# A change to a kernel

A Trainium2 kernel in raw Bass. Each change is traced through the code before it is run; then its result is given, and at the end why.

## The inputs

From the reference program:

~~~python
D_MODEL = 1024
BATCH = 1
SEQ = 1024
DEPTH = 2
N_MEM = 256
HEAD_DIM = 64
FOX_HEADS = 8
RET_HEADS = 4
MEM_HEADS = 4
FOX_W = FOX_HEADS * HEAD_DIM
RET_W = RET_HEADS * HEAD_DIM
MEM_W = MEM_HEADS * HEAD_DIM
D_MIX = FOX_W + RET_W + MEM_W
Q_BLOCK = 128
RET_CHUNK = 128
ROPE_BASE = 10000.0
EPS = 1e-6
SPLIT_SIZES = [FOX_W, FOX_W, FOX_W, FOX_W, FOX_HEADS, RET_W, RET_W, RET_W, RET_W, MEM_W, MEM_W]
D_IN = sum(SPLIT_SIZES)
SPLIT_OFFSETS = [int(o) for o in np.cumsum(SPLIT_SIZES)[:-1]]
kernel_name = "hybrid_fox_retnet_memxattn_trunk"
_drawn_inputs = setup_inputs
def setup_inputs(seed: int = 0) -> dict:
    key = jax.random.key(seed)
    ks = jax.random.split(key, 10)
    f32 = jnp.float32
    x = jax.random.normal(ks[0], (BATCH, SEQ, D_MODEL), f32)
    mem = jax.random.normal(ks[1], (BATCH, N_MEM, D_MODEL), f32)
    w_in = jax.random.normal(ks[2], (DEPTH, D_MODEL, D_IN), f32) * D_MODEL ** -0.5
    b_f = jnp.linspace(1.0, 5.0, FOX_HEADS, dtype=f32)[None, :] + 0.1 * jax.random.normal(ks[3], (DEPTH, FOX_HEADS), f32)
    w_out = jax.random.normal(ks[4], (DEPTH, D_MIX, D_MODEL), f32) * D_MIX ** -0.5
    w_mem_kv = jax.random.normal(ks[5], (DEPTH, D_MODEL, 2 * MEM_W), f32) * D_MODEL ** -0.5
    pre_norm = 1.0 + 0.02 * jax.random.normal(ks[6], (DEPTH, D_MODEL), f32)
    post_norm = 1.0 + 0.02 * jax.random.normal(ks[7], (DEPTH, D_MODEL), f32)
    mem_norm = 1.0 + 0.02 * jax.random.normal(ks[8], (DEPTH, D_MODEL), f32)
    return {"x": x, "mem": mem, "w_in": w_in, "b_f": b_f, "w_out": w_out,
            "w_mem_kv": w_mem_kv, "pre_norm": pre_norm, "post_norm": post_norm,
            "mem_norm": mem_norm}
def setup_inputs(seed=0):
    import zlib
    import numpy as np
    out = dict(_drawn_inputs(seed))
    spreads = {}
    factors = {'mem_norm': 8.0}
    for name, (base, spread) in spreads.items():
        noise = np.random.default_rng([zlib.crc32(name.encode()), seed]).standard_normal(out[name].shape)
        drawn = base * np.exp(spread * noise) if base else spread * noise
        out[name] = __import__('jax').numpy.asarray(drawn.astype(out[name].dtype))
    for name, factor in factors.items():
        out[name] = (out[name] * factor).astype(out[name].dtype)
    return out
~~~

## The kernel

This version passes the check below. Parts that the changes do not touch are left out, as marked.

~~~python
from contextlib import ExitStack
import concourse.bass as bass
from concourse import mybir
F32 = mybir.dt.float32
F16 = mybir.dt.float16
BF16 = mybir.dt.bfloat16
I32 = mybir.dt.int32
ALU = mybir.AluOpType
ACT = mybir.ActivationFunctionType
AX = mybir.AxisListType
RMAX = bass.bass_isa.ReduceOp.max
P = 128
D = 1024
S = 1024
DEPTH = 2
HD = 64
N_MEM = 256
FOX, RET, MEM = 8, 4, 4
EPS = 1e-6
ND = D // P
NT = S // P
NMT = N_MEM // P
HALF = S // 512
FOX_W, RET_W, MEM_W = FOX * HD, RET * HD, MEM * HD
# ... lines 25 to 30 left out
MKV, FFRQ, RKRV, RZ, MQ, MZ, FQ, FK, FV, FZ, WO0, WO1 = range(12)
G_PRE, G_MEM, G_ONE = range(3)
CHUNKS = [(2 * MEM_W, 0, G_MEM), (FOX + RET_W, C_FF, G_PRE), (2 * RET_W, C_RK, G_PRE), (RET_W, C_RZ, G_PRE),
# ... lines 34 to 38 left out
PJ = {}
N_PJ = 0
for _n, _c in _USES:
    PJ[_n] = N_PJ
    N_PJ += _c
assert N_PJ % 2 == 0
TR_NORM = 0
TR_RET = TR_NORM + 2 * (NMT + NT)
TR_F = TR_RET + 2 * NT
TR_ATT = TR_F + 2
ITEMS = [(0, h, t, NMT) for h in range(MEM) for t in range(NT)] + \
# ... lines 50 to 52 left out
ITEM_TR = []
# ... lines 54 to 57 left out
TR_Y = _u
N_TR = TR_Y + 2 * NT
assert N_TR % 2 == 0 and N_IT % 2 == 0
CR = 2
# ... lines 62 to 79 left out
N_SS = NMT + 2 * NT
def build(nc, x, mem, w_in, b_f, w_out, w_mkv, g_pre, g_post, g_mem, tables, out):
    ctx = ExitStack()
    with ctx:
        def sb(name, shape, dt=F32):
            return ctx.enter_context(nc.sbuf_tensor(name, shape, dt))
        def sem(name):
            return ctx.enter_context(nc.semaphore(name))
        hT = sb("hT", [P, 2, ND, S], F16)
        stage = sb("stage", [P, ND, 512])
# ... lines 90 to 99 stand in the diff
        gcol = sb("gcol", [P, 3, ND])
        gabs = sb("gabs", [P, 3, ND])
        bfb = sb("bfb", [P, FOX])
        rmax = sb("rmax", [P, ND])
        pmax = sb("pmax", [P, 1])
        amax = sb("amax", [P, 1])
        sval = sb("sval", [P, NCH])
        unsc = sb("unsc", [P, NCH])
        gs = sb("gs", [P, 2, ND])
        ssq = sb("ssq", [P, N_SS])
        msq = sb("msq", [P, N_SS])
        rstd = sb("rstd", [P, N_SS])
        negh = sb("negh", [P, 4])
        ones1 = sb("ones1", [P, 1])
        gss = sb("gss", [P, NT, 4])
        gms = sb("gms", [P, NT, 4])
        gnr = sb("gnr", [P, NT, 4])
        sc2 = sb("sc2", [P, 2, 3])
        mx = sb("mx", [P, 4])
        nm = sb("nm", [P, 4])
        rs = sb("rs", [P, 2, NT])
        rec = sb("rec", [P, 2, NT])
        ymax = sb("ymax", [P, NT])
# ... lines 123 to 136 stand in the diff
        rv = words(5120, 512).rearrange("p (a n) -> p a n", a=2)
        rot = words(5632, 512).rearrange("p (a n) -> p a n", a=2)
        qkT = words(6144, 2048, HD).rearrange("p (a b n) -> p a b n", a=2, b=2)
        aT = words(8192, 1024).rearrange("p (a n) -> p a n", a=2)
        rcr = words(9216, 256)
        rsq = words(9472, 256)
        junk = words(9728, 1024)
        state = words(10752, 512, HD).rearrange("p (a n) -> p a n", a=2)
        ro = words(11264, 512).rearrange("p (a n) -> p a n", a=2)
        rst = words(11776, 256, HD)
# ... lines 147 to 157 stand in the diff
        tr = ctx.enter_context(nc.psum_tensor("tr", [P, 2, 512], F32))
        sp = ctx.enter_context(nc.psum_tensor("sp", [P, 2, S], F32))
        ret_a, ret_o, ret_kv = sp[:, 0, 0:512], sp[:, 0, 512:1024], sp[0:HD, 1, 0:256]
        cdram = nc.dram_tensor("c_rows", (FOX, S), F32, kind="Internal").ap()
        held = sem("held")
        tab_in = sem("tab_in")
# ... lines 164 to 170 stand in the diff
        c_out = sem("c_out")
        cb_in = [sem("cb_in0"), sem("cb_in1")]
        consts = sem("consts")
# ... lines 174 to 179 left out
        ss_ok = sem("ss_ok")
        rstd_ok = sem("rstd_ok")
        xh_ok = sem("xh_ok")
        pj_full = sem("pj_full")
        pj_hi = sem("pj_hi")
        pj_free = sem("pj_free")
        silu_ok = sem("silu_ok")
        tr_full = sem("tr_full")
        tr_hi = sem("tr_hi")
        tr_free = sem("tr_free")
# ... lines 190 to 210 left out
        out_ok = sem("out_ok")
        w_views = {}
        def chunk_src(l, c):
            width, c0, _ = CHUNKS[c]
            w = w_mkv if c == MKV else (w_out if c >= WO0 else w_in)
            return w.rearrange("l (p t) n -> l p t n", p=P)[l, :, :, c0:c0 + width]
# ... lines 217 to 222 stand in the diff
            def load_w(l, c):
                q.wait_ge(w_ok, l * NCH + c + 1)
                q.sem_inc(held, 1)
                q.dma_start(stage[:, :, 0:CHUNKS[c][0]], chunk_src(l, c)).then_inc(w_in_sb, 16)
            def spread(l, u, dst, k_like, head0, s0, n):
                slot = NAT_AT[u] % 2
                q.wait_ge(pj_free, l * N_PJ + u + 1 + CR)
                for b in range(2):
                    rows = slice(HD * b, HD * b + HD)
                    hi, lo = pt[rows, slot, 0, 0:n], pt[rows, slot, 1, 0:n]
                    h = head0 + b
                    if k_like:
                        for a, part in ((0, hi), (1, lo)):
                            for r in range(2):
                                q.dma_start(dst[HD * r:HD * r + HD, h, a, s0:s0 + n], part).then_inc(stk_in[slot], 16)
# ... lines 238 to 254 stand in the diff
                load_w(l, RZ)
                load_w(l, MQ)
                load_w(l, MZ)
# ... lines 258 to 273 left out
                for h in range(2, FOX):
                    q.wait_ge(s_free, l * N_IT + N_MI + NT * (h - 1) + CR)
                    q.dma_start(cb[:, h % 2, :], cdram[h].partition_broadcast(P)).then_inc(cb_in[h % 2], 16)
                q.wait_ge(s_free, l * N_IT + N_IT + CR)
# ... lines 278 to 290 stand in the diff
            q.wait_ge(c_out, 16 * DEPTH)
        @block.gpsimd
        def _(pool):
# ... lines 294 to 303 left out
            def chunk_max(l, c):
                pool.wait_ge(amax_p, l * NCH + c + 1)
                pool.sem_inc(held, 1)
                pool.partition_all_reduce(amax[:], pmax[:], P, RMAX).then_inc(amax_a, 1)
            def inv_rms(l, j):
                pool.wait_ge(ss_ok, l * N_SS + j + 1)
                pool.sem_inc(held, 1)
                pool.tensor_scalar(msq[:, j:j + 1], ssq[:, j:j + 1], 1.0 / D, EPS, ALU.mult, ALU.add)
                pool.drain()
                pool.tensor_tensor(rstd[:, j:j + 1], msq[:, j:j + 1], negh[:, 0:1], ALU.pow).then_inc(rstd_ok, 1)
            pool.wait_ge(consts, 1)
            with pool.Fori(0, DEPTH) as l:
# ... lines 316 to 322 left out
                for s in range(NT):
                    pool.wait_ge(gss_ok, l * NT + s + 1)
                    pool.sem_inc(held, 1)
# ... lines 326 to 333 left out
        def _(act):
            def prep(l, c, k):
                if not 3 <= k <= 6:
                    return
                width, slot = CHUNKS[c][0], c % 2
                if k == 3:
                    act.wait_ge(w_scale, l * NCH + c + 1)
                    if c >= 2:
                        act.wait_ge(pj_full, l * N_FULL + n_full(LAST[c - 2] + 1))
                for dt in (2 * (k - 3), 2 * (k - 3) + 1):
                    last = act.activation(wp[:, slot, 0, dt, 0:width], stage[:, dt, 0:width], ACT.Copy,
                                          scale=gs[:, slot, dt:dt + 1])
                last.then_inc(w_hi, 1)
            def split_hi(l, u, dst, n):
                act.wait_ge(pj_full, l * N_FULL + n_full(u) + 1)
# ... lines 349 to 351 left out
                act.activation(dst, pj[:, u % 2, 0:n], ACT.Copy).then_inc(pj_hi, 1)
            def tr_split_hi(l, u, dst, shape_t):
                act.wait_ge(tr_full, l * N_TR + u + 1)
                n = shape_t * P
                src = tr[:, u % 2, 0:n]
                if len(dst.shape) == 3:
                    src = src.rearrange("p (t n) -> p t n", t=shape_t)
                act.activation(dst, src, ACT.Copy).then_inc(tr_hi, 1)
            def silu(l, u, c, width):
                act.wait_ge(pj_full, l * N_FULL + n_full(u) + 1)
                act.activation(tp[:, u % 2, 0:width], pj[:, u % 2, 0:width], ACT.Silu,
                               scale=unsc[:, c:c + 1]).then_inc(silu_ok, 1)
            def attend(l, i0, n_items):
                for i in range(i0, i0 + n_items + 1):
# ... lines 366 to 372 stand in the diff
                        j = i - 1
                        nk = ITEMS[j][3]
                        if j - 2 >= i0:
                            act.wait_ge(pv_done, l * N_IT + j - 1)
                        for b, u in enumerate(ITEM_TR[j]):
                            w = min(4, nk - 4 * b)
# ... lines 379 to 408 stand in the diff
                        split_hi(l, u, pt[:, NAT_AT[u] % 2, 0, 0:N_MEM], N_MEM)
                    else:
                        split_hi(l, u, mvs[:, 0, i - 2, :], MEM_W)
                    prep(l, FFRQ, 2 * i)
                    prep(l, FFRQ, 2 * i + 1)
                for k in range(NT):
                    prep(l, RKRV, k)
                for k in range(NT):
                    prep(l, RZ, k)
                act.wait_ge(fa_ok, l + 1)
                act.activation(fabs[:], fabs[:], ACT.Exp, scale=-1.0).then_inc(fe_ok, 1)
                act.wait_ge(fe_ok, l + 1)
                act.activation(fabs[:], fabs[:], ACT.Ln, bias=1.0).then_inc(fl_ok, 1)
# ... lines 422 to 445 left out
                for s in range(NT + 1):
# ... lines 447 to 449 left out
                    if s >= 1:
                        for b in range(2):
                            tr_split_hi(l, TR_Y + 2 * (s - 1) + b, hT[:, 0, 4 * b:4 * b + 4, (s - 1) * P:s * P], 4)
                for s in range(NT):
                    prep(l, WO1, s)
                for s in range(NT):
                    j = NMT + NT + s
                    act.wait_ge(o_ok, l * NT + s + 1)
                    act.wait_ge(ss_ok, l * N_SS + j)
                    act.activation(words(8192, 1024), ost[:, s, :], ACT.Square,
                                   accum_out=ssq[:, j:j + 1]).then_inc(ss_ok, 1)
        @block.tensor
# ... lines 462 to 475 stand in the diff
                    for a, b in ((0, 0), (0, 1), (1, 0)):
                        last = pe.matmul(pj[:, u % 2, 0:n], wp[:, c % 2, a, dt, e0:e0 + P],
                                         rhs[:, b, dt, s0:s0 + n],
                                         start=(dt == 0 and a + b == 0), stop=(dt == ND - 1 and a == 1))
                last.then_inc(pj_full, 1)
            def chunk_ready(l, c):
                pe.wait_ge(w_ok, l * NCH + c + 2)
            def transposes(l, u, srcs, rows=P):
                pe.wait_ge(tr_free, l * N_TR + u + 1)
                if rows != P:
                    pe.sem_inc(held, 1)
                for k, src in enumerate(srcs):
                    last = pe.transpose(tr[0:rows, u % 2, k * P:k * P + P], src, ident)
                last.then_inc(tr_full, 1)
            def ret_out(l, s):
# ... lines 491 to 495 left out
                for h in range(RET):
                    e = slice(h * HD, h * HD + HD)
                    last = pe.matmul(ret_o[:, e], aT[:, r, h * P:h * P + P], rv[:, r, e], start=True, stop=True)
                if s > 0:
                    for h in range(RET):
                        e = slice(h * HD, h * HD + HD)
                        last = pe.matmul(ret_o[:, 256 + h * HD:256 + h * HD + HD], qkT[:, r, 0, h * P:h * P + P],
                                         state[:, r, e], start=True, stop=True)
                last.then_inc(ro_full, 1)
            def ret_transposes(l, s):
                pe.wait_ge(kr_ok, l * NT + s + 1)
                transposes(l, TR_RET + 2 * s, [qr[:, s, h * HD:h * HD + HD] for h in range(RET)], HD)
                transposes(l, TR_RET + 2 * s + 1, [kr[:, s % 2, h * HD:h * HD + HD] for h in range(RET)], HD)
            def ret_scores(l, s):
                r = s % 2
                pe.wait_ge(tr_free, l * N_TR + TR_RET + 2 * s + 2 + CR)
                for h in range(RET):
                    last = pe.matmul(ret_a[:, h * P:h * P + P], qkT[:, r, 1, h * P:h * P + P],
                                     qkT[:, r, 0, h * P:h * P + P], start=True, stop=True)
                last.then_inc(ra_full, 1)
                if s > 0:
                    pe.wait_ge(state_ok, l * NT + s)
                for h in range(RET):
                    e = slice(h * HD, h * HD + HD)
                    last = pe.matmul(ret_kv[:, e], kz[:, r, e], rv[:, r, e], start=True, stop=True)
                last.then_inc(rkv_full, 1)
            def item_scores(l, i):
                kind, h, t, nk = ITEMS[i]
                pe.wait_ge(s_free, l * N_IT + i + 1)
                q = (qst if kind else mqst)[:, h, t * P:t * P + P]
                k = kst if kind else mkst
                for a in range(0, nk * P, 512):
                    n = min(512, nk * P - a)
                    o = sp[:, i % 2, a:a + n]
                    diag = kind and a + n == nk * P
                    pe.matmul(o, q, k[:, h, 0, a:a + n], start=True, stop=False)
                    last = pe.matmul(o, q, k[:, h, 1, a:a + n], start=False, stop=not diag)
                    if diag:
                        last = pe.matmul(sp[:, i % 2, a + n - P:a + n], ident_b, mask_b, start=False, stop=True)
                last.then_inc(s_full, 1)
            def item_transposes(l, i):
# ... lines 537 to 543 stand in the diff
                if t == 0:
                    open_unit(l, u)
                pe.wait_ge(tr_free, l * N_TR + ITEM_TR[i][-1] + 1 + CR)
                v = fvs if kind else mvs
                o = pj[:, u % 2, t * HD:t * HD + HD]
                e = slice(h * HD, h * HD + HD)
                for k in range(nk):
                    for a, b in ((0, 0), (0, 1), (1, 0)):
                        last = pe.matmul(o, pt[:, i % 2, a, k * P:k * P + P], v[:, b, k, e],
                                         start=(k == 0 and a + b == 0), stop=(k == nk - 1 and a == 1))
# ... lines 554 to 566 stand in the diff
                for j in range(NMT + NT):
# ... lines 568 to 574 stand in the diff
                    cols_unit(l, PJ["mk"] + i, MKV, memT, i * P, 0, N_MEM)
                for i in range(NMT):
                    rows_unit(l, PJ["mv"] + i, MKV, memT, i, MEM_W, MEM_W)
                chunk_ready(l, FFRQ)
                for s in range(NT):
                    rows_unit(l, PJ["ffrq"] + s, FFRQ, hT, s, 0, FOX + RET_W)
# ... lines 581 to 591 stand in the diff
                    transposes(l, TR_F + b, [fcol[:, s, :] for s in range(4 * b, 4 * b + 4)], FOX)
                chunk_ready(l, RZ)
                for s in range(NT):
                    rows_unit(l, PJ["rz"] + s, RZ, hT, s, 0, RET_W)
                chunk_ready(l, MQ)
                for i in range(4):
                    cols_unit(l, PJ["mq"] + i, MQ, hT, (i // 2) * P, 512 * (i % 2), 512)
# ... lines 599 to 626 left out
                pe.wait_ge(tr_free, l * N_TR + N_TR + CR)
# ... lines 628 to 633 left out
        def _(dve):
            def prep(l, c, k):
                width, _, g = CHUNKS[c]
                slot = c % 2
                if k < 2:
                    if k == 0:
                        dve.wait_ge(w_in_sb, l * 16 * NCH + 16 * c + 16)
                    dve.tensor_reduce(rmax[:, 4 * k:4 * k + 4], stage[:, 4 * k:4 * k + 4, 0:width], AX.X, ALU.max,
                                      apply_absolute_value=True)
                if k == 1:
                    dve.drain()
                    dve.tensor_tensor(rmax[:], rmax[:], gabs[:, g, :], ALU.mult)
                    dve.drain()
                    dve.tensor_reduce(pmax[:], rmax[:], AX.X, ALU.max).then_inc(amax_p, 1)
                if k == 2:
                    dve.wait_ge(amax_a, l * NCH + c + 1)
                    dve.tensor_scalar(amax[:], amax[:], 2.0 ** -30, None, ALU.max)
                    dve.drain()
                    power_of_two(sval[:, c:c + 1], unsc[:, c:c + 1], amax[:])
                    dve.tensor_scalar(gs[:, slot, :], gcol[:, g, :], sval[:, c:c + 1], None,
                                      ALU.mult).then_inc(w_scale, 1)
                if 3 <= k <= 6:
                    if k == 3:
                        dve.drain()
                    dve.wait_ge(w_hi, l * 4 * NCH + 4 * c + k - 2)
                    for dt in (2 * (k - 3), 2 * (k - 3) + 1):
                        last = dve.scalar_tensor_tensor(wp[:, slot, 1, dt, 0:width], stage[:, dt, 0:width],
                                                        gs[:, slot, dt:dt + 1], wp[:, slot, 0, dt, 0:width],
                                                        ALU.mult, ALU.subtract)
                    if k == 6:
                        last.then_inc(w_ok, 1)
# ... lines 665 to 672 left out
            def tr_split_lo(l, u, hi, lo, w):
                dve.wait_ge(tr_hi, l * N_HI + n_hi(u) + 1)
                src = tr[:, u % 2, 0:w * P]
                if len(hi.shape) == 3:
                    src = src.rearrange("p (t n) -> p t n", t=w)
                dve.tensor_tensor(lo, src, hi, ALU.subtract).then_inc(tr_free, 1)
            def gate(l, u, z, s, c0, width):
                dve.wait_ge(silu_ok, l * N_Z + z + 1)
                yv = y[:, s, c0:c0 + width]
                dve.tensor_tensor(yv, yv, tp[:, u % 2, 0:width], ALU.mult).then_inc(pj_free, 1)
            def rotary(src, dst, scale):
# ... lines 684 to 686 left out
                last = dve.scalar_tensor_tensor(rot[:, 1, :].rearrange("p (h j) -> p h j", j=32), s8, scale, sin_now,
                                                ALU.mult, ALU.mult)
                return last
            def rotary_sum(dst):
                t1 = rot[:, 0, :].rearrange("p (h two j) -> p h two j", two=2, j=32)
                t2 = rot[:, 1, :].rearrange("p (h two j) -> p h two j", two=2, j=32)
                d = dst.rearrange("p (h two j) -> p h two j", two=2, j=32)
                dve.tensor_tensor(d[:, :, 0, :], t1[:, :, 0, :], t2[:, :, 1, :], ALU.subtract)
                return dve.tensor_tensor(d[:, :, 1, :], t1[:, :, 1, :], t2[:, :, 0, :], ALU.add)
            def heads(ap):
                return ap.rearrange("p (h e) -> p h e", h=RET)
            def over_head(col, n=P):
                return col.unsqueeze(2).to_broadcast([n, RET, HD])
            def item_max(l, i, i0):
# ... lines 701 to 713 stand in the diff
                                  ALU.mult).then_inc(nm_ok, 1)
            def head_out(l, i):
                kind, h, t, nk = ITEMS[i]
                u = (PJ["fo"] if kind else PJ["mo"]) + h
                c = FV if kind else MKV
                c0 = (0 if kind else FOX_W + RET_W) + h * HD
                r = h % 2
                dve.wait_ge(pv_done, l * N_IT + i + 1)
                dve.reciprocal(rec[:, r, :], rs[:, r, :])
                dve.drain()
                dve.tensor_scalar(rec[:, r, :], rec[:, r, :], unsc[:, c:c + 1], None, ALU.mult)
                dve.drain()
                dve.tensor_tensor(y[:, :, c0:c0 + HD], pj[:, u % 2, :].rearrange("p (t e) -> p t e", t=NT),
# ... lines 727 to 744 stand in the diff
                                  ALU.mult, ALU.mult)
                dve.tensor_scalar(sc2[:, kind, 2:3], sval[:, cq:cq + 1], sval[:, ck:ck + 1], -(HD ** 0.5),
                                  ALU.mult, ALU.mult)
                dve.drain()
                dve.tensor_scalar(sc2[:, kind, 1:2], sc2[:, kind, 0:1], -1.0, None, ALU.mult)
                dve.drain()
            dve.wait_ge(consts, 1)
            dve.sem_inc(pj_free, CR)
# ... lines 753 to 776 stand in the diff
                        split_lo(l, i, pt[:, sl, 0, 0:N_MEM], pt[:, sl, 1, 0:N_MEM], N_MEM)
                    else:
# ... lines 779 to 784 stand in the diff
                    dve.wait_ge(pj_full, l * N_FULL + n_full(u) + 1)
                    cos_now = cos_t[:, 32 * s:32 * s + 32].unsqueeze(1).to_broadcast([P, 2 * RET, 32])
                    sin_now = sin_t[:, 32 * s:32 * s + 32].unsqueeze(1).to_broadcast([P, 2 * RET, 32])
                    dve.scalar_tensor_tensor(fcol[:, s, :], pj[:, u % 2, 0:FOX], unsc[:, FFRQ:FFRQ + 1], bfb[:],
                                             ALU.mult, ALU.add)
                    rotary(pj[:, u % 2, FOX:FOX + RET_W], None, unsc[:, FFRQ:FFRQ + 1]).then_inc(pj_free, 1)
                    dve.drain()
                    rotary_sum(qr[:, s, :])
                    prep(l, RKRV, s)
                dve.drain()
                dve.scalar_tensor_tensor(fabs[:], fcol[:], -1.0, fcol[:], ALU.mult, ALU.max).then_inc(fa_ok, 1)
# ... lines 796 to 801 stand in the diff
                        dve.wait_ge(ro_full, l * NT + n + 1)
                        if n == 0:
                            dve.tensor_copy(ro[:, r, :], ret_o[:, 0:256]).then_inc(ro_free, 1)
                        else:
                            dve.tensor_tensor(heads(rcr), heads(ret_o[:, 256:512]), over_head(xi_c), ALU.mult)
                            dve.drain()
                            dve.tensor_tensor(ro[:, r, :], ret_o[:, 0:256], rcr, ALU.add).then_inc(ro_free, 1)
# ... lines 809 to 811 left out
                        dve.tensor_reduce(gss[:, n, :], heads(rsq), AX.X, ALU.add).then_inc(gss_ok, 1)
                    if s < NT:
# ... lines 814 to 816 left out
                        dve.wait_ge(pj_full, l * N_FULL + n_full(u) + 1)
# ... lines 818 to 825 left out
                        dve.tensor_tensor(heads(kz[:, r, :]), heads(kr[:, r, :]), over_head(zeta_c),
                                          ALU.mult).then_inc(kr_ok, 1)
                    if s >= 3:
                        n = s - 3
                        dve.wait_ge(gnr_ok, l * NT + n + 1)
                        dve.tensor_tensor(heads(y[:, n, FOX_W:FOX_W + RET_W]), heads(ro[:, n % 2, :]),
                                          over_head(gnr[:, n, :]), ALU.mult)
# ... lines 833 to 842 stand in the diff
                        if n == 0:
                            dve.tensor_copy(state[:, 1, :], ret_kv).then_inc(state_ok, 1)
                        else:
                            dve.tensor_tensor(heads(rst), heads(state[:, r, :]), over_head(dc_c[0:HD, :], HD),
                                              ALU.mult)
                            dve.drain()
                            dve.tensor_tensor(state[:, 1 - r, :], rst, ret_kv, ALU.add).then_inc(state_ok, 1)
                    if s < NT:
                        prep(l, RZ, s)
                dve.wait_ge(fl_ok, l + 1)
                dve.scalar_tensor_tensor(fcol[:], fcol[:], 0.0, fabs[:], ALU.min, ALU.subtract).then_inc(lf_ok, 1)
                for b in range(2):
                    u = TR_F + b
                    dve.wait_ge(tr_full, l * N_TR + u + 1)
                    dve.tensor_tensor_scan(crow[:, 512 * b:512 * b + 512],
                                           ones1[0:FOX, :].to_broadcast([FOX, 512]), tr[0:FOX, u % 2, :],
                                           crow[:, 511:512] if b else 0.0, ALU.mult, ALU.add).then_inc(tr_free, 1)
# ... lines 860 to 889 left out
                for s in range(NT + 1):
# ... lines 891 to 901 left out
                    if s >= 1:
                        for b in range(2):
                            cs = slice((s - 1) * P, s * P)
# ... lines 905 to 908 left out
                for s in range(NT):
                    u = PJ["wo0"] + s
                    dve.wait_ge(pj_full, l * N_FULL + n_full(u) + 1)
# ... lines 912 to 917 left out
                for s in range(NT + 1):
                    if s < NT:
                        u = PJ["wo1"] + s
                        dve.wait_ge(pj_full, l * N_FULL + n_full(u) + 1)
                        dve.tensor_scalar(ost[:, s, 512:1024], pj[:, u % 2, :], fo[:, 1, s:s + 1], None,
                                          ALU.mult).then_inc(pj_free, 1)
                        dve.drain().then_inc(o_ok, 1)
                    if s >= 1:
                        n = s - 1
                        j = NMT + NT + n
                        dve.wait_ge(rstd_ok, l * N_SS + j + 1)
                        dve.scalar_tensor_tensor(ost[:, n, :], ost[:, n, :], rstd[:, j:j + 1], gpost, ALU.mult,
# ... lines 930 to 937 stand in the diff
def shape_tables():
    import numpy as np
    half = HD // 2
    freqs = (np.float32(10000.0) ** (-np.arange(half, dtype=np.float32) / np.float32(half))).astype(np.float32)
    ang = np.arange(S, dtype=np.float32)[:, None] * freqs[None, :]
    to_rows = lambda a: a.reshape(NT, P, half).transpose(1, 0, 2).reshape(P, NT * half)
    lg = np.log(1.0 - 2.0 ** (-5.0 - np.arange(RET, dtype=np.float64)))
    idx = np.arange(P, dtype=np.float64)
    diff = idx[None, :] - idx[:, None]
    decay = np.where(diff >= 0, np.exp(lg[:, None, None] * np.maximum(diff, 0)), 0.0)
# ... lines 948 to 955 stand in the diff
    import concourse.bacc as _bacc
    from concourse import mybir as _mybir
# ... lines 958 to 960 left out
    feed = [(n, _np.ascontiguousarray(inputs[n])) for n in _INS] + [("tables", shape_tables())]
# ... lines 962 to 968 left out
~~~

## The check

Each version is built for the chip and then run in the instruction-level simulator with its race detector on. The run must end, and the outputs must be finite and agree with the reference within bounds. A version can fail by a data race, a semaphore race, a deadlock, NaN or inf, wrong values, a read of memory that it has not written, or a refusal by the build. The simulator fills memory that was never written with NaN and refuses most reads of bytes that still belong to an earlier tile. The race detector takes semaphore waits and drains, with what follows from them, as order. Queue order serves between TensorE's matmuls and transposes, except in the row-tile case below; on another engine it does not order a compute instruction's write after an earlier compute instruction's read, whatever the distance. It also counts as data races, when nothing orders them, two engines on one PSUM bank and 32-partition quadrant, reads included; two matmuls from different row tiles of one tiling mode into one bank and quadrant; and two Pool instructions in which different Q7 cores both read or both write the same 16 partitions, the cores being counted from each operand's start partition. A wait on an engine's compute instruction covers its earlier compute instructions. Most reads of SBUF or PSUM bytes last written under another tensor's name are refused, padding included.

## Change 1, to the kernel above

~~~diff
--- before.py
+++ after.py
@@ -90,10 +90,10 @@
         wp = sb("wp", [P, 2, 2, ND, 512], F16)
         y = sb("y", [P, NT, D])
         cb = sb("cb", [P, 2, S])
-        tp = sb("tp", [P, 2, S])
+        tp = sb("tp", [P, 3, S])
         pt = sb("pt", [P, 2, 2, S], F16)
         region = sb("region", [P, 16384])
-        tab = sb("tab", [P, 1164])
+        tab = sb("tab", [P, 140])
         msk = sb("msk", [P, 2, P], BF16)
         fcol = sb("fcol", [P, NT, FOX])
         fabs = sb("fabs", [P, NT, FOX])
@@ -123,14 +123,16 @@
         ysc = sb("ysc", [P, NT])
         yun = sb("yun", [P, NT])
         fo = sb("fo", [P, 2, NT])
-        cos_t, sin_t = tab[:, 0:256], tab[:, 256:512]
-        decay_t = tab[:, 512:1024]
-        zeta_c, xi_c, dc_c = tab[:, 1024:1028], tab[:, 1028:1032], tab[:, 1032:1036]
-        ident = tab[:, 1036:1164]
+        zeta_c, xi_c, dc_c = tab[:, 0:4], tab[:, 4:8], tab[:, 8:12]
+        ident = tab[:, 12:140]
         ident_b, mask_b = msk[:, 0, :], msk[:, 1, :]
         def words(a, n, rows=P):
             return region[0:rows, a:a + n]
-        memT = words(0, 2048).bitcast(F16).rearrange("p (a t n) -> p a t n", a=2, t=ND)
+        xin = words(0, 8192).rearrange("p (t n) -> p t n", t=NT)
+        memin = words(14336, 2048).rearrange("p (t n) -> p t n", t=NMT)
+        rtab = words(0, 1024)
+        cos_t, sin_t, decay_t = rtab[:, 0:256], rtab[:, 256:512], rtab[:, 512:1024]
+        memT = words(12288, 2048).bitcast(F16).rearrange("p (a t n) -> p a t n", a=2, t=ND)
         qr = words(2048, 2048).rearrange("p (t n) -> p t n", t=NT)
         kr = words(4096, 512).rearrange("p (a n) -> p a n", a=2)
         kz = words(4608, 512).rearrange("p (a n) -> p a n", a=2)
@@ -147,11 +149,11 @@
         crow = words(8192, 1024, FOX)
         mqst = words(13056, 2048).bitcast(F16).rearrange("p (h n) -> p h n", h=MEM)
         mkst = words(15104, 1024).bitcast(F16).rearrange("p (h a n) -> p h a n", h=MEM, a=2)
-        mvs = words(12032, 512).bitcast(F16).rearrange("p (a t n) -> p a t n", a=2, t=NMT)
+        mvs = words(9728, 512).bitcast(F16).rearrange("p (a t n) -> p a t n", a=2, t=NMT)
         qst = words(0, 4096).bitcast(F16).rearrange("p (h n) -> p h n", h=FOX)
         kst = words(4096, 8192).bitcast(F16).rearrange("p (h a n) -> p h a n", h=FOX, a=2)
         fvs = words(12288, 4096).bitcast(F16).rearrange("p (a t n) -> p a t n", a=2, t=NT)
-        ost = words(0, 8192).rearrange("p (t n) -> p t n", t=NT)
+        ost = xin
         gpost = cb[:, 0, :]
         mzero = cb[:, 0, 0:N_MEM]
         pj = ctx.enter_context(nc.psum_tensor("pj", [P, 2, 512], F32))
@@ -164,7 +166,9 @@
         w_in_sb = sem("w_in_sb")
         g_in = sem("g_in")
         gp_in = sem("gp_in")
-        xt_in = [sem("xt_in0"), sem("xt_in1")]
+        x_in = [sem(f"x_in{s}") for s in range(NT)]
+        mem_in = sem("mem_in")
+        rtab_in = sem("rtab_in")
         xr_in = [sem("xr_in0"), sem("xr_in1")]
         st_out = [sem("st_out0"), sem("st_out1")]
         stk_in = [sem("stk_in0"), sem("stk_in1")]
@@ -217,6 +221,11 @@
         x_rows = x.rearrange("b (t p) d -> (b t) p d", p=P)
         mem_rows = mem.rearrange("b (t p) d -> (b t) p d", p=P)
         out_rows = out.rearrange("b (t p) d -> (b t) p d", p=P)
+        def norm_rows(j):
+            return xin[:, j, :] if j < NT else memin[:, j - NT, :]
+        def norm_dst(j):
+            t = j if j < NT else j - NT
+            return (hT if j < NT else memT), slice(t * P, t * P + P)
         block = ctx.enter_context(nc.Block())
         @block.sync
         def _(q):
@@ -238,17 +247,21 @@
                     else:
                         q.dma_start(dst[0:HD, h, s0:s0 + n], hi).then_inc(stk_in[slot], 16)
                         q.dma_start(dst[HD:P, h, s0:s0 + n], lo).then_inc(stk_in[slot], 16)
-            q.dma_start(tab[:], tables).then_inc(tab_in, 16)
+            for s in range(NT):
+                q.dma_start(xin[:, s, :], x_rows[s]).then_inc(x_in[s], 16)
+                if s == 1:
+                    q.dma_start(tab[:], tables[:, 0:140]).then_inc(tab_in, 16)
             q.dma_start(out_rows[0:NT // 2], x_rows[0:NT // 2]).then_inc(st_out[0], 16)
             q.dma_start(out_rows[NT // 2:NT], x_rows[NT // 2:NT]).then_inc(st_out[1], 16)
             with q.Fori(0, DEPTH) as l:
+                q.dma_start(memin, mem.rearrange("b (t p) d -> p (b t) d", p=P)).then_inc(mem_in, 16)
                 load_w(l, MKV)
-                for i in range(2):
-                    q.wait_ge(st_out[i], l * 16 * (NT // 2) + 16)
                 for g, src in ((G_PRE, g_pre), (G_MEM, g_mem)):
                     q.dma_start(gcol[:, g, :], src.rearrange("l (p t) -> l p t", p=P)[l]).then_inc(g_in, 16)
                 q.dma_start(bfb[:], b_f[l].partition_broadcast(P)).then_inc(g_in, 16)
                 load_w(l, FFRQ)
+                q.wait_ge(tr_free, l * N_TR + 2 * NT + CR)
+                q.dma_start(rtab, tables[:, 140:1164]).then_inc(rtab_in, 16)
                 for i in range(2):
                     spread(l, PJ["mk"] + i, mkst, True, 2 * i, 0, N_MEM)
                 load_w(l, RKRV)
@@ -278,13 +291,14 @@
                 q.dma_start(gpost, g_post[l].partition_broadcast(P)).then_inc(gp_in, 16)
                 load_w(l, WO1)
                 q.wait_ge(pj_free, l * N_PJ + PJ["wo0"] + CR)
+                for i in range(2):
+                    q.wait_ge(st_out[i], l * 16 * (NT // 2) + 16)
                 for s in range(2):
                     q.dma_start(tp[:, s, :], out_rows[s]).then_inc(xr_in[s], 16)
                 for s in range(NT):
-                    q.wait_ge(out_ok, l * NT + s + 1)
-                    q.dma_start(out_rows[s], tp[:, s % 2, :]).then_inc(st_out[s % 2], 16)
+                    q.wait_ge(out_ok, l * NT + s + 1 + CR)
+                    q.dma_start(out_rows[s], xin[:, s, :]).then_inc(st_out[s % 2], 16)
                     if s + 2 < NT:
-                        q.wait_ge(st_out[s % 2], l * 16 * (NT // 2) + 16 * (s // 2) + 32)
                         q.dma_start(tp[:, s % 2, :], out_rows[s + 2]).then_inc(xr_in[s % 2], 16)
             for i in range(2):
                 q.wait_ge(st_out[i], 16 + DEPTH * 16 * (NT // 2))
@@ -366,7 +380,7 @@
                     if i < i0 + n_items:
                         kind, h, t, nk = ITEMS[i]
                         act.wait_ge(nm_ok, l * N_IT + i + 1)
-                        act.activation(tp[:, i % 2, 0:nk * P], tp[:, i % 2, 0:nk * P], ACT.Exp,
+                        act.activation(tp[:, i % 3, 0:nk * P], tp[:, i % 3, 0:nk * P], ACT.Exp,
                                        bias=nm[:, i % 4:i % 4 + 1], scale=sc2[:, kind, 0:1],
                                        accum_out=rs[:, h % 2, t:t + 1]).then_inc(p_ok, 1)
                     if i > i0:
@@ -379,30 +393,26 @@
                             tr_split_hi(l, u, pt[:, j % 2, 0, 512 * b:512 * b + w * P], w)
             act.wait_ge(tab_in, 16)
             with act.Fori(0, DEPTH) as l:
-                def load_rows(j):
-                    src = mem_rows[j] if j < NMT else out_rows[j - NMT]
-                    act.dma_start(tp[:, j % 2, :], src).then_inc(xt_in[j % 2], 16)
-                for i in range(2):
-                    act.wait_ge(st_out[i], l * 16 * (NT // 2) + 16)
-                load_rows(0)
-                load_rows(1)
-                for j in range(NMT + NT + 1):
-                    if j < NMT + NT:
-                        act.wait_ge(xt_in[j % 2], l * 16 * ((NMT + NT) // 2) + 16 * (j // 2) + 16)
-                        if j >= 1:
-                            act.wait_ge(ss_ok, l * N_SS + j)
-                        act.activation(junk, tp[:, j % 2, :], ACT.Square,
-                                       accum_out=ssq[:, j:j + 1]).then_inc(ss_ok, 1)
+                def squares(j):
+                    if j < NT:
+                        act.wait_ge(x_in[j], 16)
+                        if j == 0:
+                            act.wait_ge(out_ok, l * NT + CR)
+                    elif j == NT:
+                        act.wait_ge(mem_in, l * 16 + 16)
                     if j >= 1:
-                        m = j - 1
-                        for b in range(2):
-                            dst = memT[:, 0, 4 * b:4 * b + 4, m * P:m * P + P] if m < NMT else \
-                                hT[:, 0, 4 * b:4 * b + 4, (m - NMT) * P:(m - NMT) * P + P]
-                            tr_split_hi(l, TR_NORM + 2 * m + b, dst, 4)
-                        if j + 1 < NMT + NT:
-                            load_rows(j + 1)
-                    if j >= 2:
-                        prep(l, MKV, j - 2)
+                        act.wait_ge(ss_ok, l * N_SS + j)
+                    act.activation(junk, norm_rows(j), ACT.Square, accum_out=ssq[:, j:j + 1]).then_inc(ss_ok, 1)
+                squares(0)
+                squares(1)
+                for j in range(NT + NMT):
+                    if j + 2 < NT + NMT:
+                        squares(j + 2)
+                    dst, cs = norm_dst(j)
+                    for b in range(2):
+                        tr_split_hi(l, TR_NORM + 2 * j + b, dst[:, 0, 4 * b:4 * b + 4, cs], 4)
+                    if j >= 1:
+                        prep(l, MKV, j - 1)
                 for i in range(4):
                     u = i
                     if i < 2:
@@ -462,14 +472,16 @@
         def _(pe):
             def open_unit(l, u):
                 pe.wait_ge(pj_free, l * N_PJ + u + 1)
-            def rows_unit(l, u, c, lhs, t, c0, n):
-                open_unit(l, u)
-                for dt in range(ND):
+            def rows_unit(l, u, c, lhs, t, c0, n, tiles=(0, ND)):
+                if tiles[0] == 0:
+                    open_unit(l, u)
+                for dt in range(*tiles):
                     for a, b in ((0, 0), (0, 1), (1, 0)):
                         last = pe.matmul(pj[:, u % 2, 0:n], lhs[:, a, dt, t * P:t * P + P],
                                          wp[:, c % 2, b, dt, c0:c0 + n],
                                          start=(dt == 0 and a + b == 0), stop=(dt == ND - 1 and a == 1))
-                last.then_inc(pj_full, 1)
+                if tiles[1] == ND:
+                    last.then_inc(pj_full, 1)
             def cols_unit(l, u, c, rhs, e0, s0, n):
                 open_unit(l, u)
                 for dt in range(ND):
@@ -537,7 +549,7 @@
                 pe.wait_ge(p_ok, l * N_IT + i + 1)
                 nk = ITEMS[i][3]
                 for b, u in enumerate(ITEM_TR[i]):
-                    transposes(l, u, [tp[:, i % 2, k * P:k * P + P] for k in range(4 * b, min(nk, 4 * b + 4))])
+                    transposes(l, u, [tp[:, i % 3, k * P:k * P + P] for k in range(4 * b, min(nk, 4 * b + 4))])
             def item_values(l, i):
                 kind, h, t, nk = ITEMS[i]
                 u = (PJ["fo"] if kind else PJ["mo"]) + h
@@ -554,13 +566,14 @@
                 last.then_inc(pv_done, 1)
             def attend(l, i0, n_items):
                 end = i0 + n_items
-                for i in range(i0, end + 3):
+                item_scores(l, i0)
+                for i in range(i0, end + 2):
+                    if i + 1 < end:
+                        item_scores(l, i + 1)
+                    if i0 <= i - 2:
+                        item_values(l, i - 2)
                     if i < end:
-                        item_scores(l, i)
-                    if i0 <= i - 3:
-                        item_values(l, i - 3)
-                    if i0 <= i - 1 < end:
-                        item_transposes(l, i - 1)
+                        item_transposes(l, i)
             pe.wait_ge(consts, 1)
             pe.wait_ge(tab_in, 16)
             with pe.Fori(0, DEPTH) as l:
@@ -568,7 +581,7 @@
                     pe.wait_ge(xh_ok, l * (NMT + NT) + j + 1)
                     for b in range(2):
                         transposes(l, TR_NORM + 2 * j + b,
-                                   [tp[:, j % 2, k:D:ND] for k in range(4 * b, 4 * b + 4)])
+                                   [norm_rows(j)[:, k:D:ND] for k in range(4 * b, 4 * b + 4)])
                 pe.wait_ge(tr_free, l * N_TR + TR_RET + CR)
                 chunk_ready(l, MKV)
                 for i in range(2):
@@ -581,11 +594,14 @@
                 chunk_ready(l, RKRV)
                 for s in range(NT + 2):
                     if s < NT:
-                        rows_unit(l, PJ["rkrv"] + s, RKRV, hT, s, 0, 2 * RET_W)
+                        rows_unit(l, PJ["rkrv"] + s, RKRV, hT, s, 0, 2 * RET_W, (0, ND // 2))
+                    if 1 <= s <= NT:
+                        ret_transposes(l, s - 1)
                     if s >= 2:
                         ret_out(l, s - 2)
+                    if s < NT:
+                        rows_unit(l, PJ["rkrv"] + s, RKRV, hT, s, 0, 2 * RET_W, (ND // 2, ND))
                     if 1 <= s <= NT:
-                        ret_transposes(l, s - 1)
                         ret_scores(l, s - 1)
                 pe.wait_ge(lf_ok, l + 1)
                 for b in range(2):
@@ -701,13 +717,13 @@
                 kind, h, t, nk = ITEMS[i]
                 n = nk * P
                 dve.wait_ge(s_full, l * N_IT + i + 1)
-                if i - 2 >= i0:
-                    dve.wait_ge(tr_full, l * N_TR + ITEM_TR[i - 2][-1] + 1)
+                if i - 3 >= i0:
+                    dve.wait_ge(tr_full, l * N_TR + ITEM_TR[i - 3][-1] + 1)
                 if kind and t == 0:
                     dve.wait_ge(cb_in[h % 2], l * 16 * (FOX // 2) + 16 * (h // 2) + 16)
                 dve.sem_inc(held, 1)
                 bias = cb[:, h % 2, 0:n] if kind else mzero
-                dve.tensor_tensor_reduce(tp[:, i % 2, 0:n], sp[:, i % 2, 0:n], bias, 1.0, -3.0e38, ALU.add, ALU.max,
+                dve.tensor_tensor_reduce(tp[:, i % 3, 0:n], sp[:, i % 2, 0:n], bias, 1.0, -3.0e38, ALU.add, ALU.max,
                                          mx[:, i % 4:i % 4 + 1]).then_inc(s_free, 1)
                 dve.drain()
                 dve.tensor_scalar(nm[:, i % 4:i % 4 + 1], mx[:, i % 4:i % 4 + 1], sc2[:, kind, 1:2], None,
@@ -727,18 +743,19 @@
                                   rec[:, r, :].unsqueeze(2).to_broadcast([P, NT, HD]), ALU.mult).then_inc(pj_free, 1)
             def attend(l, i0, n_items):
                 end = i0 + n_items
-                for i in range(i0, end + 3):
-                    if i < end:
-                        item_max(l, i, i0)
-                    j = i - 2
+                item_max(l, i0, i0)
+                for i in range(i0, end + 2):
+                    if i + 1 < end:
+                        item_max(l, i + 1, i0)
+                    j = i - 1
                     if i0 <= j < end:
                         nk = ITEMS[j][3]
                         for b, u in enumerate(ITEM_TR[j]):
                             w = min(4, nk - 4 * b)
                             sl = slice(512 * b, 512 * b + w * P)
                             tr_split_lo(l, u, pt[:, j % 2, 0, sl], pt[:, j % 2, 1, sl], w)
-                    if i0 <= i - 3 and ITEMS[i - 3][2] == NT - 1:
-                        head_out(l, i - 3)
+                    if i0 <= i - 2 and ITEMS[i - 2][2] == NT - 1:
+                        head_out(l, i - 2)
                 dve.drain()
             def attention_scale(kind, cq, ck):
                 dve.tensor_scalar(sc2[:, kind, 0:1], unsc[:, cq:cq + 1], unsc[:, ck:ck + 1], HD ** -0.5,
@@ -753,24 +770,23 @@
             dve.sem_inc(tr_free, CR)
             dve.sem_inc(s_free, CR)
             dve.sem_inc(w_ok, 1)
+            dve.sem_inc(out_ok, CR)
             dve.wait_ge(tab_in, 16)
             with dve.Fori(0, DEPTH) as l:
                 dve.wait_ge(g_in, l * 48 + 48)
                 dve.scalar_tensor_tensor(gabs[:], gcol[:], -1.0, gcol[:], ALU.mult, ALU.max).then_inc(gabs_ok, 1)
-                for j in range(NMT + NT + 1):
-                    if j < NMT + NT:
-                        dve.wait_ge(rstd_ok, l * N_SS + j + 1)
-                        dve.tensor_scalar(tp[:, j % 2, :], tp[:, j % 2, :], rstd[:, j:j + 1], None,
+                for j in range(-1, NT + NMT):
+                    if j + 1 < NT + NMT:
+                        dve.wait_ge(rstd_ok, l * N_SS + j + 2)
+                        dve.tensor_scalar(norm_rows(j + 1), norm_rows(j + 1), rstd[:, j + 1:j + 2], None,
                                           ALU.mult).then_inc(xh_ok, 1)
+                    if j >= 0:
+                        dst, cs = norm_dst(j)
+                        for b in range(2):
+                            tr_split_lo(l, TR_NORM + 2 * j + b, dst[:, 0, 4 * b:4 * b + 4, cs],
+                                        dst[:, 1, 4 * b:4 * b + 4, cs], 4)
                     if j >= 1:
-                        m = j - 1
-                        for b in range(2):
-                            t_, c_ = (memT, m) if m < NMT else (hT, m - NMT)
-                            cs = slice(c_ * P, c_ * P + P)
-                            tr_split_lo(l, TR_NORM + 2 * m + b, t_[:, 0, 4 * b:4 * b + 4, cs],
-                                        t_[:, 1, 4 * b:4 * b + 4, cs], 4)
-                    if j >= 2:
-                        prep(l, MKV, j - 2)
+                        prep(l, MKV, j - 1)
                 for i in range(4):
                     if i < 2:
                         sl = NAT_AT[i] % 2
@@ -779,6 +795,8 @@
                         split_lo(l, i, mvs[:, 0, i - 2, :], mvs[:, 1, i - 2, :], MEM_W)
                     prep(l, FFRQ, 2 * i)
                     prep(l, FFRQ, 2 * i + 1)
+                dve.wait_ge(rtab_in, l * 16 + 16)
+                dve.sem_inc(held, 1)
                 for s in range(NT):
                     u = PJ["ffrq"] + s
                     dve.drain()
@@ -796,6 +814,13 @@
                 dve.tensor_scalar(sc2[:, 0, 0:1], unsc[:, RKRV:RKRV + 1], HD ** -0.5, None, ALU.mult)
                 dve.drain()
                 for s in range(NT + 3):
+                    if 1 <= s <= NT:
+                        n = s - 1
+                        r = n % 2
+                        for b in range(2):
+                            u = TR_RET + 2 * n + b
+                            dve.wait_ge(tr_full, l * N_TR + u + 1)
+                            dve.tensor_copy(qkT[:, r, b, :], tr[0:HD, u % 2, :]).then_inc(tr_free, 1)
                     if 2 <= s < NT + 2:
                         n = s - 2
                         r = n % 2
@@ -833,10 +858,6 @@
                     if 1 <= s <= NT:
                         n = s - 1
                         r = n % 2
-                        for b in range(2):
-                            u = TR_RET + 2 * n + b
-                            dve.wait_ge(tr_full, l * N_TR + u + 1)
-                            dve.tensor_copy(qkT[:, r, b, :], tr[0:HD, u % 2, :]).then_inc(tr_free, 1)
                         dve.wait_ge(ra_full, l * NT + n + 1)
                         dve.tensor_tensor(aT[:, r, :], ret_a, decay_t, ALU.mult).then_inc(ra_ok, 1)
                         dve.wait_ge(rkv_full, l * NT + n + 1)
@@ -930,8 +951,7 @@
                                                  ALU.mult)
                         dve.drain()
                         dve.wait_ge(xr_in[n % 2], l * 16 * (NT // 2) + 16 * (n // 2) + 16)
-                        dve.tensor_tensor(tp[:, n % 2, :], tp[:, n % 2, :], ost[:, n, :],
-                                          ALU.add).then_inc(out_ok, 1)
+                        dve.tensor_tensor(ost[:, n, :], tp[:, n % 2, :], ost[:, n, :], ALU.add).then_inc(out_ok, 1)
 LAST = {MKV: PJ["mv"] + NMT - 1, FFRQ: PJ["ffrq"] + 7, RKRV: PJ["rkrv"] + 7, RZ: PJ["rz"] + 7, MQ: PJ["mq"] + 3,
         MZ: PJ["mz"] + 7, FQ: PJ["fq"] + 7, FK: PJ["fk"] + 7, FV: PJ["fv"] + 7, FZ: PJ["fz"] + 7,
         WO0: PJ["wo0"] + 7, WO1: PJ["wo1"] + 7}
@@ -948,8 +968,8 @@
     zeta = np.exp(lg[None, :] * (P - 1 - idx)[:, None])
     xi = np.exp(lg[None, :] * (idx + 1)[:, None])
     dc = np.broadcast_to(np.exp(lg * P)[None, :], (P, RET))
-    return np.concatenate([to_rows(np.cos(ang)), to_rows(np.sin(ang)), decay.transpose(1, 0, 2).reshape(P, RET * P),
-                           zeta, xi, dc, np.eye(P)], axis=1).astype(np.float32)
+    return np.concatenate([zeta, xi, dc, np.eye(P), to_rows(np.cos(ang)), to_rows(np.sin(ang)),
+                           decay.transpose(1, 0, 2).reshape(P, RET * P)], axis=1).astype(np.float32)
 _INS = ['x', 'mem', 'w_in', 'b_f', 'w_out', 'w_mem_kv', 'pre_norm', 'post_norm', 'mem_norm']
 def kernel(**inputs):
     import numpy as _np
~~~

### Trace

1. The hunks, in order.
 - `tp` grows to 3 slots and `tab` shrinks to 140 words.
 - `xin` (region words 0–8192), `memin` (14336–16384) and `rtab` (0–1024) are new. `memT` moves to 12288, `mvs` to 9728, and `ost = xin`.
 - Semaphores `xt_in` become `x_in[8]`, `mem_in`, `rtab_in`.
 - `norm_rows` and `norm_dst` put x at j 0–7 and mem at j 8–9.
 - Sync: x is loaded once, `memin` per layer, `rtab` after the x transposes. The `st_out` waits move to before the `tp` reload, and stores read `xin`.
 - ACT: exp uses `i % 3`; the norm runs two squares ahead; its row loads and `st_out` waits go.
 - PE: `rows_unit` can be halved, `attend` is reordered, norm transposes read `norm_rows`, and retention transposes move between the halves.
 - DVE: the same re-slotting, `out_ok` preset by CR, norm in place, `qkT` copies earlier, and the last add goes into `ost`.
 - The table columns are reordered.

2. Space: `tp` gains 1024 words (4096 B) and `tab` loses 1164 − 140 = 1024 words (4096 B). The net is zero, so the total that was built before is unchanged.

3. Tables: `zeta, xi, dc, eye` fill 4+4+4+128 = 140 columns, matching `tab[:, 12:140]`. Columns 140:1164 hold cos, sin and decay in the order of `rtab`'s slices 0:256, 256:512, 512:1024. This closes.

4. Can `rtab` overwrite x row 0 too early? Sync waits `tr_free >= l*N_TR + 2*NT + CR`, which is 18 in layer 0: 2 preset plus units 0–15, the eight x rows. DVE gives those increments after `tr_hi`, which follows PE's transposes. The row's ACT square precedes through `ss_ok` and `rstd_ok`. DVE reads the table only after `rtab_in`. The wait does not depend on the later `spread` calls, so no cycle arises.

5. Do `mvs` (9728–10240) and `junk` (9728–10752) collide? Squares end before the last norm unit; PE waits `tr_free >= TR_RET + CR` before the mk and mv units, and ACT and DVE write `mvs` after `pj_full`. Retention scratch ends at 9728 (`rsq`) and resumes at 10752 (`state`). `kst` covered part of the old `mvs` as well; the new overlap is its head 5. The order of the FK units against memory attention lies in left-out lines, but units run in blocks.

6. `memT` 12288–14336 is read by mk and mv; `mqst` is written by `spread` after later `pj_free` counts. `memin` overlaps `mkst` at 15104, and mk units start after every norm transpose. In layer 1 `memin` is issued after Sync waited on `pj_free` for the units before wo0. Those cover the `fvs` readers.

7. Norm trips: j=-1 scales row 0; j=0 scales row 1 and splits row 0; j=2 runs prep k=1 after scale 3; j=3 runs k=2 after scale 4; j=7 runs k=6; j=9 runs k=8. The old code also ran k=1 after scale 3 and k=2 after scale 4, so Pool's left-out placement of `chunk_max` meets the same dependence. ACT squares 0 and 1 come before the loop, and squares(9) runs at j=7. `ss_ok` waits keep one junk writer at a time.

8. Attention, i0 = 0. PE issues scores 0, scores 1, transposes 0, then scores 2, transposes 1, then scores 3, values 0, transposes 2. DVE: max 0, max 1, max 2 with lo 0, max 3 with lo 1. Max 3 writes `tp` slot 0 and waits `tr_full` of item 0, issued two trips earlier. Values 0 need lo 0, which needs hi 0 after exp 1; both are ready. Scores 2 wait `s_free` of 3, met by the preset 2 plus max 0. On the last trip, i = end+1, PE does values end−1 and DVE its head_out. `pt` slot j%2 is rewritten after `pv_done` of j−2. No cycle, and `nm` slots 4 apart are ordered through `tr_full` and `p_ok`.

9. Retention, s = 3: PE does half of unit 3, transposes 2 (`kr_ok` from DVE trip 2), ret_out 1, the second half, scores 2. DVE trip 3 copies `qkT` for n=2 first, then waits `ro_full` for 1, then unit 3, then `ra_full` for 2. Each DVE wait follows PE's order. The copy for n=2 overwrites slot 0, last read by ret_scores 0, whose `ra_full` DVE took in trip 1. The open accumulation is in `pj`, and the interposed matmuls write `tr` and `sp` banks. This closes.

10. What separates the output stores from the next layer's in-place norm? Layer 0 ends with `q.dma_start(out_rows[s], xin[:, s, :]).then_inc(st_out[s % 2], 16)`, so each store reads an `xin` row until its `st_out` increment. In layer 1 DVE runs `dve.tensor_scalar(norm_rows(j + 1), norm_rows(j + 1), ...)`, which writes those same rows.
 Before, the stores read `tp`, and both Sync and ACT waited on `st_out` before anything replaced those bytes. Both early waits are gone.

11. Layer-1 chain to that write: `squares(0)` waits `x_in[0] >= 16`, already true, and `out_ok >= 1*8 + 2 = 10`. `out_ok` reaches 10 when DVE's add for row 7 completes, which is the same event that lets Sync issue the row-7 store (7+1+2 = 10). ACT squares row 0, Pool computes `rstd`, DVE writes. For row 7 the chain is `ss_ok`, `rstd_ok`, write. None of it carries `st_out`.
 Pool's layer opening is partly left out, but the printed `inv_rms` waits only on `ss_ok`.

12. Does another DMA semaphore close it? DVE waits `g_in >= 96` in layer 1, and those loads are issued on Sync after the stores. The Trainium skill's DMA page says completion is not FIFO per issuing engine. It does say that, within one queue of one SDMA engine, a later descriptor's completion means an earlier one has finished reading, so on silicon the overlap may be harmless. But the check takes waits and drains as order, and no wait here names the stores' completion. The old code itself waited `st_out` before a same-queue reload of `tp`.

13. Where is `st_out` next waited? Sync waits `st_out[i] >= l*64 + 16`, i.e. 80 in layer 1, after `pj_free` of wo0, long after the norm writes. That orders the DRAM rows against the residual reload, not `xin` against DVE. The residual itself is correct: 16 from the copy plus four stores of 16 per parity makes 80. A reload of `out_rows[s + 2]` touches another row than store s, and its `tp` slot was released by `out_ok`.

14. Weighing: space, tables, region moves, attention and retention close. The fault left is the write-after-read between layer 0's stores from `xin` (rows 6 and 7 closest in time) and DVE's layer-1 scaling of those rows, with no semaphore path. Values would usually survive, so the detector would report it rather than the comparison. The remaining doubt is whether the detector credits same-queue DMA order through `g_in`. The forecast is a data race.

Verdict before the run: it fails with a data race (chance of passing: 23 in 100).

### Result

The version passed the check.

## Why change 1 passed

A near version failed with a data race:

~~~text
RaceCondition: Single-core race (core 0)
WRITE(region) without proper synchronization with prior op READ(region) which is PE instruction #154, but this WRITE is only synchronized with PE instructions through #152.
Prior Instruction I-2714 :  PE Matmult out=[dt.float32@pj_set+512:[[1024, 128], [1, 256]]] in=[dt.float16@wp_set+4352:[[16384, 128], [1, 256]], dt.float16@region_set+24704:[[32768, 128], [1, 128]]] start_tensor_calc=False stop_tensor_calc=False tile_size=(128, 128) tile_position=(0, 0) 
[cut]
~~~

From that version to this one:

~~~diff
--- before.py
+++ after.py
@@ -150,5 +150,5 @@
         mqst = words(13056, 2048).bitcast(F16).rearrange("p (h n) -> p h n", h=MEM)
         mkst = words(15104, 1024).bitcast(F16).rearrange("p (h a n) -> p h a n", h=MEM, a=2)
-        mvs = words(12032, 512).bitcast(F16).rearrange("p (a t n) -> p a t n", a=2, t=NMT)
+        mvs = words(9728, 512).bitcast(F16).rearrange("p (a t n) -> p a t n", a=2, t=NMT)
         qst = words(0, 4096).bitcast(F16).rearrange("p (h n) -> p h n", h=FOX)
         kst = words(4096, 8192).bitcast(F16).rearrange("p (h a n) -> p h a n", h=FOX, a=2)
~~~

The place that could most easily have broken is the pair `memT` and `mvs`. This change moves `memT` to words 12288–14336; `mvs = words(9728, 512)` keeps it clear.

With `words(12032, 512)`, `mvs` would span 12032–12544, and its low half, `mvs[:, 1, ...]`, would start at 12288, on `memT[:, 0, 0, :]`. The message fits. `region_set+24704` in float16 is word 12352: `memT[:, 0, 0, 128:256]`, the operand of the second mv unit. `pj_set+512` is slot 1, and `wp_set+4352` is the b=1 plane at dt 0, column 256. The writer is cut off; it is likely DVE's `split_lo(l, i, mvs[:, 0, i - 2, :], mvs[:, 1, i - 2, :], MEM_W)` at i=2. Its wait covers only the first mv unit, likely ending at #152, so #154 is unordered. The rule is the check's: a write needs a wait that covers another engine's earlier read. In the kernel before the change, `memT` lay at 0–2048, so `mvs` at 12032 touched none of it.

At 9728 `mvs` lies on `junk`, whose squares precede the mv units through `xh_ok` and the `tr_free` wait.

The output stores from `xin` are likely ordered by `dve.wait_ge(g_in, l * 48 + 48)`: the awaited loads follow them on Sync.

On a chip. No chip run of this version is shown, and a pass in the simulator leaves that open.

The trace in hindsight. Step 12 went wrong. It found `dve.wait_ge(g_in, l * 48 + 48)`, noted that the loads behind it are issued on Sync after the stores, and then dismissed it because "no wait here names the stores' completion". A DVE overwrite of `xin` needs only the stores' reads to be over. The Trainium skill's DMA page says that a later descriptor's completion in one queue of one engine means the earlier one has finished reading. The stores and `gcol` loads both have 128 partitions outermost, so by that page both use 16 engines. Of what a wait covers beyond its own instruction, the check's text names the case of an engine's compute instruction, which covers its earlier compute instructions, and otherwise speaks of "what follows from them"; the stores and loads are DMAs. That the detector credits exactly this path is likely, not shown by the message.

Steps 10, 11 and 13 are right that no `st_out` wait stands before the write. Step 14 goes wrong where it concludes "with no semaphore path" and forecasts a data race; the passing version shows no such fault.

Step 5 tested the new `mvs` address against `junk` and `kst`, but did not compare 12032–12544 with the new `memT`, and so missed what the move prevents.

To carry over. When one view of a shared region moves, intersect its new word range with every other view by plane and by lifetime. When a removed wait guarded a DMA's source, check whether a wait on a later DMA of that queue, over the same engines, already proves the read finished.
